# A change to a kernel

A Trainium2 kernel in raw Bass. Each change is traced through the code before it is run; then its result is given, and at the end why.

## The inputs

From the reference program:

~~~python
D_MODEL = 1024
BATCH = 1
SEQ = 512
DEPTH = 1
D_RWKV = D_MODEL
RWKV_HEAD = 64
RWKV_HEADS = D_RWKV // RWKV_HEAD
LORA_W = 64
LORA_A = 64
LORA_G = 128
DECAY_SCALE = math.exp(-0.5)
GN_EPS = 64e-5
D_CONV = D_MODEL
CONV_WIDTH = 31
N_EXPERTS = 64
TOP_K = 8
N_GROUPS = 8
TOPK_GROUPS = 4
D_EXPERT = 256
D_SHARED = 256
ROUTED_SCALE = 2.5
MOE_BLOCK = 1024
N_BRANCH = 2
LN_EPS = 1e-5
RW_SPLITS = (D_RWKV, D_RWKV, D_RWKV, LORA_W, LORA_W, LORA_A, LORA_A, LORA_G)
RW_COLS = sum(RW_SPLITS)
P_TOTAL = RW_COLS + 2 * D_CONV + N_BRANCH * D_MODEL
kernel_name = "hybrid_rwkv7_conformer_moe_encoder"
_drawn_inputs = setup_inputs
def setup_inputs(seed: int = 0) -> dict:
    key = jax.random.key(seed)
    ks = iter(jax.random.split(key, 48))
    L, D, E, F, Fs = DEPTH, D_MODEL, N_EXPERTS, D_EXPERT, D_SHARED
    beta = (8.0 * DEPTH) ** -0.25
    nrm = lambda shape, s: jax.random.normal(next(ks), shape, jnp.float32) * s
    uni = lambda shape, lo, hi: jax.random.uniform(next(ks), shape, jnp.float32, lo, hi)
    gain = lambda shape: 1.0 + nrm(shape, 0.05)
    return {
        "x": nrm((BATCH, SEQ, D), 1.0),
        "c": nrm((BATCH, D), 1.0),
        "ada_w": nrm((L, D, 6 * D), 0.5 * D ** -0.5),
        "ada_b": nrm((L, 6 * D), 0.02),
        "w_in": nrm((L, D, P_TOTAL), D ** -0.5),
        "shift_mu": uni((L, 2, RW_COLS), 0.0, 0.5),
        "w0": uni((L, 2, D_RWKV), -5.0, 1.0),
        "w_up": nrm((L, 2, LORA_W, D_RWKV), 0.1),
        "a0": nrm((L, 2, D_RWKV), 0.2),
        "a_up": nrm((L, 2, LORA_A, D_RWKV), 0.5 * LORA_A ** -0.5),
        "g_up": nrm((L, LORA_G, D_RWKV), LORA_G ** -0.5),
        "k_k": 0.85 + nrm((L, D_RWKV), 0.05),
        "k_a": gain((L, D_RWKV)),
        "r_k": nrm((L, RWKV_HEADS, RWKV_HEAD), 0.1),
        "lnx_w": gain((L, D_RWKV)),
        "lnx_b": nrm((L, D_RWKV), 0.02),
        "conv_w": nrm((L, CONV_WIDTH, D_CONV), CONV_WIDTH ** -0.5),
        "conv_b": nrm((L, D_CONV), 0.02),
        "cnorm_w": gain((L, D_CONV)),
        "cnorm_b": nrm((L, D_CONV), 0.02),
        "cpw_w": nrm((L, D_CONV, D), beta * D_CONV ** -0.5),
        "cpw_b": nrm((L, D), 0.02),
        "gate_b": nrm((L, N_BRANCH, D), 0.1),
        "w_o": nrm((L, D, D), beta * D ** -0.5),
        "ln1_w": gain((L, D)),
        "ln1_b": nrm((L, D), 0.02),
        "router_w": nrm((L, D, E), D ** -0.5),
        "router_b": nrm((L, E), 0.01),
        "exp_gate": nrm((L, E, D, F), D ** -0.5),
        "exp_up": nrm((L, E, D, F), D ** -0.5),
        "exp_down": nrm((L, E, F, D), beta * F ** -0.5),
        "sh_gate": nrm((L, D, Fs), D ** -0.5),
        "sh_up": nrm((L, D, Fs), D ** -0.5),
        "sh_down": nrm((L, Fs, D), beta * Fs ** -0.5),
        "ln2_w": gain((L, D)),
        "ln2_b": nrm((L, D), 0.02),
    }
def setup_inputs(seed=0):
    import zlib
    import numpy as np
    out = dict(_drawn_inputs(seed))
    spreads = {}
    factors = {'lnx_b': 2.804, 'conv_b': 2.867, 'cnorm_b': 3.016, 'ln2_b': 2.943, 'cnorm_w': 2.823}
    for name, (base, spread) in spreads.items():
        noise = np.random.default_rng([zlib.crc32(name.encode()), seed]).standard_normal(out[name].shape)
        drawn = base * np.exp(spread * noise) if base else spread * noise
        out[name] = __import__('jax').numpy.asarray(drawn.astype(out[name].dtype))
    for name, factor in factors.items():
        out[name] = (out[name] * factor).astype(out[name].dtype)
    return out
~~~

## The kernel

This version passes the check below. Parts that the changes do not touch are left out, as marked.

~~~python
from contextlib import ExitStack
import math
import concourse.bass as bass
from concourse import mybir
F32 = mybir.dt.float32
I32 = mybir.dt.int32
F32R = mybir.dt.float32r
ALU = mybir.AluOpType
ACT = mybir.ActivationFunctionType
AX_X = mybir.AxisListType.X
P = 128
T = 512
D = 1024
KC = D // P
TT = T // P
# ... lines 16 to 36 left out
    def wait(self, but=0):
# ... lines 38 to 51 left out
    def sb(self, name, shape, dt=F32):
        return self.ctx.enter_context(self.nc.sbuf_tensor(f"{self.stage}_{name}", list(shape), dt))
# ... lines 54 to 59 left out
C = 64
# ... lines 61 to 65 left out
    def keep(ap, base, pattern, mult, op=ALU.is_ge):
        ch(nc.gpsimd.affine_select(out=ap, in_=ap, compare_op=op, fill=0.0, base=base, pattern=pattern,
                                   channel_multiplier=mult))
# ... lines 69 to 108 left out
def modulation_and_norm(nc, g, x, c, ada_w, ada_b, shift_mu, conv_w, conv_b, cnorm_w, cnorm_b, cpw_b, gate_b,
                        w0, a0, k_k, k_a, r_k, lnx_w, lnx_b, w_in):
    with ExitStack() as ctx:
# ... lines 112 to 118 left out
        xs = s.sb("x", [P, TT, D])
# ... lines 120 to 124 left out
        lo = g["lo"][:].rearrange("p a t -> p (a t)")
# ... lines 126 to 128 left out
        mv = s.sb("mv", [P, TT, 2])
        std = s.sb("std", [P, TT])
        rstd = s.sb("rstd", [P, TT])
# ... lines 132 to 136 left out
        x_in, c_in, w_high = s.sem("x_in"), s.sem("c_in"), s.sem("w_high")
# ... lines 138 to 140 left out
        silu_done, mod_done, var_done, std_done, xn_done, tp_done, tp_used, dve, masks = (s.sem(n) for n in (
            "silu_done mod_done var_done std_done xn_done tp_done tp_used dve masks".split()))
        rows_in, rows_turned, rows_read = s.sem("rows_in"), s.sem("rows_turned"), s.sem("rows_read")
# ... lines 144 to 147 left out
        def _(sp):
            sp.dma_start(ccol[:], columns(c[0])).then_inc(c_in, 16)
            sp.dma_start(xs[:], x[0].rearrange("(n p) d -> p n d", p=P)).then_inc(x_in, 16)
# ... lines 151 to 159 left out
        def _(act):
            def load_rows(to, at, vec):
                n = vec.shape[0]
                act.dma_start(to[at:at + n], vec).then_inc(rows_in, 16)
# ... lines 164 to 167 left out
            act.dma_start(cwr, conv_w[0]).then_inc(rows_in, 16)
# ... lines 169 to 183 left out
            nc.scalar.activation(std[:], mv[:, :, 1], ACT.Sqrt, bias=g["eps"][:, 0:1]).then_inc(std_done, 1)
            def high(n):
                act.wait_ge(w_pre[n], 16)
                nc.scalar.activation(g["w_hi"][:, n], g["w"][:, n], ACT.Copy).then_inc(w_high, 1)
            for n in range(2):
                high(n)
            for k in range(KC):
                act.wait_ge(tp_used, k + 1)
                nc.scalar.activation(g["u_hi"][:, k], u1[:, k], ACT.Copy).then_inc(tp_high, 1)
# ... lines 193 to 197 left out
        def _(pe):
            def turn(k):
                for t in range(TT):
                    ins = nc.tensor.transpose(tp[k % 4][:, t * P:(t + 1) * P], xn[:, t, k * P:(k + 1) * P], g["ident"][:])
                ins.then_inc(tp_done, 1)
            pe.wait_ge(rows_in, 16 * ROW_LOADS)
# ... lines 204 to 240 left out
        def _(v):
# ... lines 242 to 262 left out
            v.wait_ge(x_in, 16)
# ... lines 264 to 267 left out
            for t in range(TT):
                nc.vector.bn_aggr(mv[:, t, :], stats[:, t, :, :]).then_inc(var_done, 1)
            v.wait_ge(std_done, 1)
            ch(nc.vector.reciprocal(rstd[:], std[:]))
            for t in range(TT):
                nc.vector.tensor_scalar(xn[:, t, :], xs[:, t, :], mv[:, t, 0:1], rstd[:, t:t + 1],
                                        ALU.subtract, ALU.mult).then_inc(xn_done, 1)
# ... lines 275 to 280 left out
            def u_of(h):
# ... lines 282 to 286 left out
                for k in range(4 * h, 4 * h + 4):
                    v.wait_ge(tp_done, k + 1)
# ... lines 289 to 312 left out
RAW, SPLIT, BANKS_P, N_ST = 5, 4, 5, 4
# ... lines 314 to 334 left out
def projections_and_conv(nc, g, ada_w, ada_b, w_in, cpw_w, w_up, a_up):
    with ExitStack() as ctx:
# ... lines 337 to 343 left out
        lo, inb0, wst0, GC, kk0, kd0, sq0, par = (g[n] for n in ("lo", "inb0", "wst0", "GC", "kk0", "kd", "sq", "par"))
        QRI, KB = [g["QRI0"], g["QRI1"]], [g["KB0"], g["KB1"]]
# ... lines 346 to 362 left out
        bank = [s.ps(f"bank{i}") for i in range(BANKS_P)]
# ... lines 364 to 371 left out
        S = {n: s.sem(n) for n in names}
# ... lines 373 to 383 left out
        def _(sp):
# ... lines 385 to 399 left out
            def load_scan():
# ... lines 401 to 403 left out
                for j in (0, 2):
                    sp.dma_start(lo[:, j], g["lora"][j]).then_inc(S["lora_in"], 16)
                for d in range(2):
                    sp.dma_start(lo[HEADS[1 - d], 1], g["lora"][1, HEADS[d]]).then_inc(S["lora_in"], 16)
# ... lines 408 to 414 left out
            sp.dma_start(brow[:], ada_b[0, 2 * D:].rearrange("(r p) -> r p", p=MG)).then_inc(S["brow_in"], 16)
            for n in range(RAW, N + RAW + 3):
# ... lines 417 to 429 left out
                if m == N_U:
                    sp.wait_ge(S["mrow_done"], 1)
                    sp.dma_start(g["mod"][0, 2 * D:].rearrange("(r p) -> r p", p=MG), mrow[:]).then_inc(S["mod_out"], 16)
# ... lines 433 to 436 left out
        def _(pool):
# ... lines 438 to 440 left out
            def decay_and_rate(d):
# ... lines 442 to 451 left out
                nc.gpsimd.tensor_tensor(tw[d], Ls[d], tw[d], ALU.subtract).then_inc(S["edone"], 1)
# ... lines 453 to 544 left out
        def _(act):
            def high(n):
# ... lines 547 to 549 left out
                nc.scalar.activation(w_hi[:, n % SPLIT], w[:, n % RAW], ACT.Copy).then_inc(S["w_high"], 1)
            def evict(n):
                kind, i = TILES[n]
                src, out = bank[n % BANKS_P][:], taken[n % BANKS_P]
                act.wait_ge(S["tile_done"], n + 1)
                if kind == "hb":
                    if i >= 2:
                        wait_taken(act, n - 3)
                    nc.scalar.activation(sg[:, i % 2], src, ACT.Sigmoid).then_inc(out, 1)
                elif kind == "ga":
                    nc.scalar.activation(wait_stored(act, n), src, ACT.Sigmoid, bias=cols[:, 4, i:i + 1]).then_inc(out, 1)
                elif kind == "gb":
                    nc.scalar.activation(gb[:, i], src, ACT.Sigmoid, bias=cols[:, 5, i:i + 1]).then_inc(out, 1)
                elif kind in RKV or kind == "lora":
                    tile = TILE0[kind] + i
                    nc.scalar.activation(wait_stored(act, n), src, ACT.Copy, scale=mu[:, 2, tile:tile + 1]).then_inc(S["base_done"], 1)
            def read_part(c):
# ... lines 567 to 569 left out
                nc.scalar.activation(part[:, c % 2], pmod[:], ACT.Copy).then_inc(S["part_done"], 1)
# ... lines 571 to 574 left out
            def root():
                act.wait_ge(S["var_done"], 1)
                nc.scalar.activation(rs[:], pstat[:], ACT.Sqrt, bias=g["eps"][:, 0:1]).then_inc(S["std_done"], 1)
# ... lines 578 to 582 left out
            def high_h():
                act.wait_ge(S["tile_done"], N_U)
                for k in range(KC):
                    act.wait_ge(S["silu"], k + 1)
                    nc.scalar.activation(u_hi[:, k], hc[:, k], ACT.Copy).then_inc(S["h_high"], 1)
            ch = Chain(act, S["achain"])
            def squares_kk():
                act.wait_ge(S["inb_in"], 48)
                act.wait_ge(S["mod_done"], KC)
                nc.scalar.activation(kk0, inb0[:, 1], ACT.Copy, scale=par[:, 0, 4:5]).then_inc(S["kk_done"], 1)
# ... lines 593 to 609 left out
            for n in range(N):
# ... lines 611 to 620 left out
                if n == 4 * KC:
                    act.wait_ge(S["lora_in"], 64)
                    nc.scalar.activation(lo[:, 2], lo[:, 2], ACT.Sigmoid).then_inc(S["lo_tanh"], 1)
# ... lines 624 to 628 left out
                if n == E_CONV + 8:
                    nc.scalar.activation(lo[:, 0], lo[:, 0], ACT.Tanh).then_inc(S["lo_tanh"], 1)
# ... lines 631 to 643 left out
        def _(v):
# ... lines 645 to 651 left out
            def evict(n):
                kind, i = TILES[n]
                src, out = bank[n % BANKS_P], taken[n % BANKS_P]
                if kind == "ha":
                    v.wait_ge(S["tile_done"], n + 1)
                    wait_taken(v, n - 1)
                    nc.vector.tensor_tensor(hp[:, i, PAD:PAD + T], src[:], sg[:, i % 2], ALU.mult).then_inc(out, 1)
# ... lines 659 to 665 left out
                elif kind == "cpw":
                    v.wait_ge(S["tile_done"], n + 1)
                    nc.vector.scalar_tensor_tensor(wait_stored(v, n), src[:], cols[:, 3, i:i + 1], gb[:, i],
                                                   ALU.add, ALU.mult).then_inc(out, 1)
            def taps(count):
                for _ in range(count):
# ... lines 672 to 677 left out
                    src = hp[:, k, j:j + T]
# ... lines 679 to 687 left out
            def centre():
                v.wait_ge(S["mean_done"], 1)
                for k in range(KC):
                    nc.vector.tensor_tensor(hc[:, k], hc[:, k], pstat[:], ALU.subtract).then_inc(S["cent"], 1)
# ... lines 692 to 700 left out
            def split_h():
                for k in range(KC):
                    v.wait_ge(S["h_high"], k + 1)
                    nc.vector.tensor_tensor(u_lo[:, k], hc[:, k], u_hi[:, k].bitcast(F32), ALU.subtract).then_inc(S["h_split"], 1)
            for k in range(4, KC):
                nc.vector.tensor_tensor(u_lo[:, k], g["u1T"][:, k], u_hi[:, k].bitcast(F32), ALU.subtract).then_inc(S["u_split"], 1)
# ... lines 707 to 742 left out
def constants(nc, g):
    with ExitStack() as ctx:
# ... lines 745 to 748 left out
        def _(pool):
# ... lines 750 to 754 left out
            nc.gpsimd.memset(g["mean1024"][:], 1.0 / D).then_inc(done, 1)
# ... lines 756 to 769 left out
HEADS = [slice(h * HD, (h + 1) * HD) for h in range(2)]
# ... lines 771 to 802 left out
def rwkv(nc, g, w_up, a_up, g_up):
    uses = UnitUses().use
    with ExitStack() as ctx:
        s = Scope(nc, ctx, "rwkv")
        inb = [g["inb0"], s.sb("inb1", [P, 3, T])]
        lo = g["lo"]
# ... lines 809 to 819 left out
        GC = g["GC"]
        QRI, KB = [g["QRI0"], g["QRI1"]], [g["KB0"], g["KB1"]]
# ... lines 822 to 830 left out
        yf, fsq, rstd, yn = (s.sb(n, [P, T]) for n in ("yf", "fsq", "rstd", "yn"))
# ... lines 832 to 840 left out
        S = {n: s.sem(n) for n in names}
# ... lines 842 to 894 left out
        def _(pool):
# ... lines 896 to 898 left out
            def decay_and_rate(q):
# ... lines 900 to 913 left out
                nc.gpsimd.tensor_tensor(Es[:], Ls[:], lw[:], ALU.subtract).then_inc(S["edone"], 1)
# ... lines 915 to 972 left out
        def _(pe):
# ... lines 974 to 1021 left out
            def turn(key):
                name, J, _ = key
                p, d = divmod(J, 2)
                if name == "TV":
                    pe.wait_ge(in_ready[p % 2], 48 * (p // 2 + 1))
                o = begin(key)
                for i in range(QUAD):
                    ns = slice(2 * i, 2 * i + 2)
                    src = {"TV": inb[p % 2][:, 2, i * P:(i + 1) * P], "TQ": flat(QRI[d][:, 0, ns]), "TK": flat(KB[d][:, 0, ns]),
                           "TB": flat(KB[d][:, 1, ns])}[name]
                    ins = nc.tensor.transpose(o[:, 0, i * P:(i + 1) * P], src, g["ident"][:])
                end(ins, key)
# ... lines 1034 to 1081 left out
            def sums(J, at):
# ... lines 1083 to 1085 left out
                for i in range(QUAD):
                    for h in range(2):
                        n, c = QUAD * h + i, 2 * i + of_y
                        cs, ks = slice(c * C, (c + 1) * C), HEADS[of_y]
# ... lines 1090 to 1092 left out
                    for h in range(2):
# ... lines 1094 to 1096 left out
                        cs, ks = slice(c * C, (c + 1) * C), HEADS[of_s]
# ... lines 1098 to 1115 left out
            def fill(J, at):
                for key in fills(J, at):
# ... lines 1118 to 1125 left out
                    else:
                        {"TV": turn, "TQ": turn, "TK": turn, "TB": turn, "MV": values, "GB": gram, "GK": gram, "ZW": low_rank, "SS": norm_kk, "BO": bonus, "G": gate, "MEAN": mean,
# ... lines 1128 to 1157 left out
        def _(act):
            ch = Chain(act, S["achain"])
            def copied(key, dst, src, scale=1.0):
                now_read(nc.scalar.activation(dst, src, ACT.Copy, scale=scale), key)
            def squares(p):
                act.wait_ge(in_ready[p % 2], 48 * (p // 2 + 1))
                nc.scalar.activation(kk[p % 2][:], inb[p % 2][:, 1], ACT.Copy, scale=par[:, p, 4:5]).then_inc(S["kk_done"], 1)
# ... lines 1165 to 1184 left out
            def turned(J, j):
# ... lines 1186 to 1188 left out
                nc.scalar.activation(Tts[J % 2][:].rearrange("p n t -> p (n t)"), tbank[:], ACT.Copy).then_inc(S["tt_ready"], 1)
            def by_head(o):
                return o[:, 0].rearrange("p (i h t) -> p h i t", i=QUAD, h=2)
            def next_state(J, n):
                c = order(J % 2)[n]
                act.wait_ge(S["s_full"], 7 * J + n + 1)
                nc.scalar.activation(Sb[:, (n + 1) % 2], sbank[:, c * C:(c + 1) * C], ACT.Copy,
# ... lines 1196 to 1199 left out
            def root(key):
                o = wait_full(act, key)
                now_read(nc.scalar.activation(nrm[:], o[:, 0], ACT.Sqrt) if key[0] == "SS" else
                         nc.scalar.activation(rstd[:], o[:, 0], ACT.Sqrt, bias=g["eps"][:, 1:2]), key)
            def fill(J, at):
                for key in fills(J, at):
                    name, n, k = key
                    if name in ("SS", "VAR"):
                        root(key)
                    elif name == "Z" and k < NCH - 1:
                        next_state(n, k)
                    elif name == "AC":
                        o = wait_full(act, key)
                        ch.mark(nc.scalar.activation(AC[:, 0:QUAD].rearrange("p u a t -> p (u a t)"), o[:, 0], ACT.Copy))
# ... lines 1214 to 1236 left out
            for J in range(JOBS):
# ... lines 1238 to 1240 left out
                for j in range(1, STEPS + 1):
                    fill(J, f"A{j}")
                    turned(J, j)
# ... lines 1244 to 1249 left out
            ch.mark(nc.scalar.activation(AC[:, 0:QUAD].rearrange("p u a t -> p (u a t)"), o[:, 0], ACT.Copy))
# ... lines 1251 to 1255 left out
            root(("VAR", PAIRS - 1, 0))
        @block.vector
        def _(v):
# ... lines 1259 to 1267 left out
            def inverse_deviation(p, quarter):
                wait_read(v, ("VAR", p, 0))
                cs = slice(quarter * P, (quarter + 1) * P)
                ch.mark(nc.vector.reciprocal(rstd[:, cs], rstd[:, cs]))
# ... lines 1272 to 1291 left out
            def natural(src):
                nc.vector.transpose(Tn[:].rearrange("p n t -> p (n t)"), src).then_inc(S["tn_ready"], 1)
# ... lines 1294 to 1301 left out
            def centre(key):
                o = wait_full(v, key)
                now_read(nc.vector.tensor_tensor(yf[:], yf[:], o[:, 0], ALU.subtract), key)
                wait_read(v, key)
                v.sem_inc(S["cent"], 1)
            def merge(p, part):
                if part == 0:
                    ch.wait()
                    ch(nc.vector.tensor_tensor(yn[:], yf[:], rstd[:], ALU.mult))
# ... lines 1311 to 1323 left out
            def read_out(key):
                d = key[1] % 2
                o = wait_full(v, key)
                for a in range(2):
                    ins = nc.vector.tensor_tensor(RP[:, :, a].rearrange("p (i b) t -> p b i t", b=2),
                                                  QRI[d][:, 1 + a].rearrange("p (i b) t -> p b i t", b=2),
                                                  o[:].rearrange("p b (i a t) -> p b i a t", i=QUAD, a=2)[:, :, :, a], ALU.subtract)
# ... lines 1331 to 1380 left out
E = 64
F_EXP = 256
# ... lines 1383 to 1387 left out
MAX_BLOCKS = (T * TOP_K - E) // P + E
SLOTS = 2
# ... lines 1390 to 1392 left out
BIG = 1e30
NO_ROW = 65536
GRP, GCOLS = 3, 4
FIRST_OWN, OWN = 7, 4
ON_PE = 5
def row_of(vec):
    return vec.partition_broadcast(P)
def mix_and_route(nc, g, x, w_o, ln1_w, ln1_b, router_w, router_b, sh_gate, sh_up, sh_down):
    with ExitStack() as ctx:
        s = Scope(nc, ctx, "mix")
        wo = s.sb("wo", [P, KC, D])
        rows = s.sb("rows", [P, 5, D])
# ... lines 1405 to 1411 stand in the diff
        rw = s.sb("rw", [P, KC, E])
        rb = s.sb("rb", [P, E])
        shw = s.sb("shw", [P, KC, 2, F_EXP])
        hT = g["u1T"][:, 0:2]
        hs = s.sb("hs", [P, 2, T])
        sc = s.sb("sc", [P, TT, E])
        sel = s.sb("sel", [P, TT, E])
        m8 = s.sb("m8", [P, TT, GROUPS, 8])
        gsx = s.sb("gsx", [P, TT, 12])
        t8 = s.sb("t8", [P, TT, 8])
        gr = s.sb("gr", [P, TT, 12])
        er = s.sb("er", [P, TT, E])
# ... lines 1424 to 1426 left out
        ones = s.sb("ones", [P, P])
        before = s.sb("before", [P, P])
        upto = s.sb("upto", [P, P])
        iob = s.sb("iob", [E, E])
        cnt = s.sb("cnt", [E, 3])
        rk = s.sb("rk", [P, TT, E])
        rest = s.sb("rest", [P, TT, E])
        place = s.sb("place", [P, P])
        cols = s.sb("cols", [P, TT, GRP * GCOLS])
        nb = s.sb("nb", [E, 1])
        nbr = s.sb("nbr", [E, P])
# ... lines 1438 to 1447 stand in the diff
        block = ctx.enter_context(nc.Block())
        @block.sync
        def _(sp):
            for k in range(KC):
                sp.dma_start(wo[:, k], w_o[0, k * P:(k + 1) * P]).then_inc(wo_in[k], 16)
            sp.dma_start(xs[:], x[0].rearrange("(n p) d -> p n d", p=P)).then_inc(x_in, 16)
            mod = g["mod"][0]
            for n, vec in enumerate((mod[2 * D:3 * D], ln1_w[0], ln1_b[0], mod[4 * D:5 * D], mod[3 * D:4 * D])):
                sp.dma_start(rows[:, n], row_of(vec)).then_inc(rows_in, 16)
            sp.dma_start(rw[:], router_w[0].rearrange("(k p) n -> p k n", p=P)).then_inc(rt_in, 16)
            sp.dma_start(rb[:], row_of(router_b[0])).then_inc(rt_in, 16)
            sp.dma_start(shw[:, :, 0], sh_gate[0].rearrange("(k p) n -> p k n", p=P)).then_inc(sh_in, 16)
            sp.dma_start(shw[:, :, 1], sh_up[0].rearrange("(k p) n -> p k n", p=P)).then_inc(sh_in, 16)
            for t in range(TT):
                sp.wait_ge(u2_ready, t + 1)
                sp.dma_start(g["u2d"][t * P:(t + 1) * P], xs[:, t]).then_inc(u2_out, 16)
            sp.wait_ge(mixed, TT)
            sp.dma_start(g["shd"], sh_down[0].rearrange("(c p) n -> p c n", p=P)).then_inc(shd_in, 16)
            sp.wait_ge(u2_out, 16 * TT)
            sp.wait_ge(shd_in, 16)
        @block.gpsimd
        def _(pool):
# ... lines 1470 to 1475 left out
            nc.gpsimd.affine_select(out=before[:], in_=before[:], compare_op=ALU.is_gt, fill=0.0, base=0,
                                    pattern=[[1, P]], channel_multiplier=-1).then_inc(consts, 1)
            nc.gpsimd.affine_select(out=upto[:], in_=upto[:], compare_op=ALU.is_ge, fill=0.0, base=0,
                                    pattern=[[1, P]], channel_multiplier=-1).then_inc(consts, 1)
            nc.gpsimd.iota(iob[:], pattern=[[1, E]], base=0, channel_multiplier=0,
                           allow_small_or_imprecise_dtypes=True).then_inc(consts, 1)
            nc.gpsimd.iota(place[:], pattern=[[1, P]], base=1, channel_multiplier=0,
                           allow_small_or_imprecise_dtypes=True).then_inc(cols_set, 1)
            for n, step in ((0, 1), (GCOLS, TOP_K)):
                nc.gpsimd.iota(cols[:, :, n], pattern=[[0, TT]], base=0, channel_multiplier=step,
                               allow_small_or_imprecise_dtypes=True).then_inc(cols_set, 1)
                nc.gpsimd.iota(cols[:, :, n + 1], pattern=[[step * P, TT]], base=0, channel_multiplier=0,
                               allow_small_or_imprecise_dtypes=True).then_inc(cols_set, 1)
                nc.gpsimd.memset(cols[:, :, n + 2], -float(NO_ROW)).then_inc(cols_set, 1)
            pool.wait_ge(cols_set, 7)
# ... lines 1491 to 1537 stand in the diff
                ins = nc.tensor.matmul(bank[2][0:E, 0:1], A[:, t], ones[:, 0:1], start=(t == 0), stop=(t == TT - 1))
            ins.then_inc(cnt_done, 1)
            for t in range(TT):
                o = bank[3][:, t * E:(t + 1) * E]
# ... lines 1542 to 1563 stand in the diff
        @block.vector
        def _(v):
            ch = Chain(v, dve)
            v.wait_ge(rows_in, 80)
# ... lines 1568 to 1602 stand in the diff
                    ch.mark(nc.vector.max(m8[:, t, q], sel[:, t, q * PER_GROUP:(q + 1) * PER_GROUP]))
                ch.wait()
                ch(nc.vector.tensor_tensor(gsx[:, t, 4:12], m8[:, t, :, 0], m8[:, t, :, 1], ALU.add))
                ch(nc.vector.max(t8[:, t], gsx[:, t]))
                ch(nc.vector.match_replace(gr[:, t], t8[:, t], gsx[:, t], -BIG))
                ch(nc.vector.tensor_scalar(gr[:, t], gr[:, t], -BIG / 2, -BIG, ALU.is_gt, ALU.mult))
                gv = gr[:, t, 4:12].unsqueeze(2).broadcast_to([P, GROUPS, PER_GROUP])
                ch(nc.vector.tensor_tensor(sel[:, t].rearrange("p (q n) -> p q n", q=GROUPS),
                                           sel[:, t].rearrange("p (q n) -> p q n", q=GROUPS), gv, ALU.add))
                ch(nc.vector.max(t8[:, t], sel[:, t]))
                ch(nc.vector.match_replace(er[:, t], t8[:, t], sel[:, t], -3e38))
                ch(nc.vector.tensor_scalar(A[:, t], er[:, t], -2e38, None, ALU.is_lt))
                v.sem_inc(a_ready, 1)
                ch(nc.vector.tensor_tensor(wgt[:, t], sc[:, t], A[:, t], ALU.mult))
                ch(nc.vector.tensor_reduce(ws[:, t:t + 1], wgt[:, t], AX_X, ALU.add))
# ... lines 1618 to 1623 stand in the diff
                nc.vector.tensor_tensor(hT[:, f], hs[:, f], bank[5 + 2 * f][:], ALU.mult).then_inc(up_read, 1)
            v.wait_ge(mixed, TT)
            shared_product(0)
            v.wait_ge(cnt_done, 1)
            for j in range(3):
                ch.mark(nc.vector.tensor_scalar(cnt[:, j:j + 1], bank[2][0:E, 0:1], float(P * (j + 1)), None, ALU.is_gt))
            ch.wait()
            ch(nc.vector.tensor_reduce(nb[:], cnt[:], AX_X, ALU.add))
            v.sem_inc(nb_ready, 1)
            for t in range(TT):
                v.wait_ge(pos_done, TT)
                nc.vector.scalar_tensor_tensor(g["pos"][:, :, t], bank[3][:, t * E:(t + 1) * E], 1.0, A[:, t],
# ... lines 1636 to 1638 left out
            ch.mark(nc.vector.tensor_tensor(own(0), rk[:], A[:], ALU.subtract))
            ch(nc.vector.tensor_copy(own(1), wgt[:]))
            ch(nc.vector.tensor_tensor(rest[:], wgt[:], own(1), ALU.subtract))
            ch(nc.vector.tensor_copy(own(2), rest[:]))
            ch.mark(nc.vector.tensor_tensor(own(3), rest[:], own(2), ALU.subtract))
# ... lines 1644 to 1646 left out
            ch(nc.vector.tensor_copy(ci[:], bank[0][0:E, 0:1]))
# ... lines 1648 to 1652 left out
            ch.mark(nc.vector.tensor_scalar(g["table"][0:1, E:NBT], bank[1][0:1, 0:OVER], float(E - 1), None, ALU.min))
            ch.mark(nc.vector.tensor_scalar(g["table"][0:1, NBT:NBT + 1], bank[1][0:1, P:P + 1], float(E - 1), None, ALU.add))
            ch(nc.vector.tensor_tensor(g["c0"][:, E:NBT], place[:, 0:OVER], bank[1][:, E:E + OVER], ALU.subtract))
            ch(nc.vector.tensor_scalar(g["c0"][:, E:NBT], g["c0"][:, E:NBT], float(P), None, ALU.mult))
def moe(nc, g, exp_gate, exp_up, exp_down, ln2_w, ln2_b):
    with ExitStack() as ctx:
        s = Scope(nc, ctx, "moe")
        raw = [s.sb(f"raw{p}", [P, 2, KC, F_EXP]) for p in range(SLOTS)]
        w_hi = [s.sb(f"w_hi{p}", [P, KC, 2, F_EXP], F32R) for p in range(SLOTS)]
        w_lo = [s.sb(f"w_lo{p}", [P, KC, 2, F_EXP], F32R) for p in range(SLOTS)]
        wd = [s.sb(f"wd{p}", [P, 2, D]) for p in range(SLOTS)]
        xg = [s.sb(f"xg{p}", [P, D]) for p in range(SLOTS)]
        x_hi, x_lo = (s.sb(n, [P, KC, P], F32R) for n in ("x_hi", "x_lo"))
        S_ = s.sb("S", [P, TT, P], BF16)
# ... lines 1667 to 1669 left out
        y = [s.sb(f"y{p}", [P, D]) for p in range(SLOTS)]
        val = s.sb("val", [P, NBT, GRP])
        idx = [s.sb(f"idx{p}", [P, 1], I32) for p in range(SLOTS)]
        sidx = [s.sb(f"sidx{p}", [P, 1], I32) for p in range(SLOTS)]
# ... lines 1674 to 1677 left out
        g_in, u_in, d_in, gathered, scattered = ([s.sem(f"{n}{p}") for p in range(SLOTS)] for n in (
            "g_in", "u_in", "d_in", "gathered", "scattered"))
        (s_built, i_done, i_ready, x_zero, x_turned, x_high, x_split, w_high, w_split, h_done, silu_done, hm_done,
         h_turned, h_read, d_done, y0_read, y1_read, dch, held, rows_in, y_zero) = (s.sem(n) for n in (
             "s_built i_done i_ready x_zero x_turned x_high x_split w_high w_split h_done silu_done hm_done "
             "h_turned h_read d_done y0_read y1_read dch held rows_in y_zero").split())
# ... lines 1684 to 1699 left out
        def _(sp):
# ... lines 1701 to 1708 left out
            for n, vec in enumerate((g["mod"][0][5 * D:6 * D], ln2_w[0], ln2_b[0])):
                sp.dma_start(g["last_rows"][:, n], row_of(vec)).then_inc(rows_in, 16)
# ... lines 1711 to 1730 left out
            sp.wait_ge(rows_in, 48)
        @block.gpsimd
        def _(pool):
            def gather(b, q):
                hold(pool, i_ready, b + 1, held)
                pool.indirect_dma_start(out=xg[q][:], out_offset=None, in_=g["u2d"][:],
                                        in_offset=bass.IndirectOffsetOnAxis(ap=idx[q][:, 0:1], axis=0),
                                        bounds_check=T - 1, oob_is_err=False).then_inc(gathered[q], 16)
            def scatter_rows(q):
                pool.indirect_dma_start(out=g["ybuf"][:], out_offset=bass.IndirectOffsetOnAxis(ap=sidx[q][:, 0:1], axis=0),
                                        in_=y[q][:], in_offset=None, bounds_check=T * TOP_K - 1, oob_is_err=False) \
# ... lines 1742 to 1746 left out
            for q in range(SLOTS):
                nc.gpsimd.memset(xg[q][:], 0.0).then_inc(x_zero, 1)
                nc.gpsimd.memset(y[q][:], 0.0).then_inc(y_zero, 1)
                nc.gpsimd.memset(sidx[q][:], T * TOP_K).then_inc(y_zero, 1)
            pool.wait_ge(x_zero, SLOTS)
            for q in range(SLOTS):
                gather(q, q)
            pool.wait_ge(y_zero, 2 * SLOTS)
            for q in range(SLOTS):
# ... lines 1756 to 1774 left out
        def _(pe):
# ... lines 1776 to 1788 left out
            def hidden(b, p):
# ... lines 1790 to 1797 left out
                ins.then_inc(h_done, 1)
# ... lines 1799 to 1839 left out
        def _(act):
            def high(b, p, n):
                act.wait_ge(g_in[p], 16 * (n + 1))
                act.wait_ge(u_in[p], 16 * (n + 1))
                for c in range(4):
                    ks = slice(2 * c, 2 * c + 2)
                    nc.scalar.activation(w_hi[p][:, ks].rearrange("p k w f -> p w k f"), raw[p][:, :, ks], ACT.Copy) \
                       .then_inc(w_high, 1)
            def read_x(b):
                for h in range(2):
                    act.wait_ge(x_turned, 2 * b + h + 1)
                    nc.scalar.activation(x_hi[:, 4 * h:4 * h + 4], pX[h][:].rearrange("p (k t) -> p k t", k=4), ACT.Copy) \
                       .then_inc(x_high, 1)
            def silu(b):
                act.wait_ge(h_done, b + 1)
                nc.scalar.activation(hs[:], pH[:, 0:F_EXP], ACT.Silu).then_inc(silu_done, 1)
            def read_hidden(b):
                act.wait_ge(h_turned, b + 1)
                nc.scalar.activation(hT[:], pT[:, 0:2 * P].rearrange("p (f t) -> p f t", f=2), ACT.Copy).then_inc(h_read, 1)
            def read_y(b, q, n):
# ... lines 1860 to 1862 left out
                nc.scalar.activation(y[q][:, 0:512], pY[0][:], ACT.Copy, scale=val[:, bass.ds(b, 1), 2]).then_inc(y0_read, 1)
# ... lines 1864 to 1883 left out
        def _(v):
            ch = Chain(v, dch)
            def match(b, q):
                e = expert(v, b)
                ch.mark(nc.vector.tensor_copy(g["rhs"][:, q, :, FIRST_OWN:FIRST_OWN + OWN], g["own"][:, e].rearrange("p a t c -> p (a t) c")))
                ch(nc.vector.tensor_scalar(pos[:], g["pos"][:, e].rearrange("p a t -> p (a t)"),
                                           g["c0"][:, bass.ds(b, 1)], None, ALU.subtract))
# ... lines 1891 to 1896 left out
            def rows(b, q):
# ... lines 1898 to 1900 left out
            def low(b, p):
                for c in range(4):
                    ks = slice(2 * c, 2 * c + 2)
                    v.wait_ge(w_high, 4 * b + c + 1)
                    nc.vector.tensor_tensor(w_lo[p][:, ks].rearrange("p k w f -> p w k f"), raw[p][:, :, ks],
                                            w_hi[p][:, ks].rearrange("p k w f -> p w k f").bitcast(F32), ALU.subtract) \
                      .then_inc(w_split, 1)
            def x_low(b):
                for h in range(2):
                    v.wait_ge(x_high, 2 * b + h + 1)
                    nc.vector.tensor_tensor(x_lo[:, 4 * h:4 * h + 4], pX[h][:].rearrange("p (k t) -> p k t", k=4),
                                            x_hi[:, 4 * h:4 * h + 4].bitcast(F32), ALU.subtract).then_inc(x_split, 1)
# ... lines 1913 to 1915 left out
            def read_y(b, q, n):
# ... lines 1917 to 1919 left out
                nc.vector.tensor_scalar(y[q][:, 512:D], pY[1][:], val[:, bass.ds(b, 1), 2], None, ALU.mult).then_inc(y1_read, 1)
# ... lines 1921 to 1950 left out
            v.wait_ge(rows_in, 48)
            nc.vector.tensor_scalar(g["last_rows"][:, 0], g["last_rows"][:, 0], 1.0, None, ALU.add)
def last_norm(nc, g, out):
    with ExitStack() as ctx:
        s = Scope(nc, ctx, "last")
        rows = g["last_rows"]
# ... lines 1957 to 1959 left out
        mv = s.sb("mv", [P, TT, 2])
        rstd, shift = s.sb("rstd", [P, TT]), s.sb("shift", [P, TT])
        bank = [s.ps(f"bank{i}") for i in range(8)]
        (normed, scaled, last_ready, var_done, std_done, ready, out_ready, stored, dve, summed, paired) = (s.sem(n) for n in (
# ... lines 1964 to 1994 left out
        def _(act):
            for t in range(TT):
                act.wait_ge(var_done, t + 1)
                nc.scalar.activation(rstd[:, t:t + 1], mv[:, t, 1:2], ACT.Sqrt, bias=g["eps"][:, 0:1]).then_inc(std_done, 1)
# ... lines 1999 to 2002 left out
        def _(v):
            ch = Chain(v, dve)
            for t in range(TT):
# ... lines 2006 to 2017 left out
                ch(nc.vector.scalar_tensor_tensor(acc[:, t], g["x1"][:, t], ALPHA, acc[:, t], ALU.mult, ALU.add))
# ... lines 2019 to 2021 left out
                nc.vector.bn_aggr(mv[:, t], st[:, t]).then_inc(var_done, 1)
# ... lines 2023 to 2029 left out
            nc.vector.tensor_tensor(acc[:, t], acc[:, t], rows[:, 2], ALU.add).then_inc(last_ready, 1)
        @block.gpsimd
        def _(pool):
            def shift_rows(t):
                pool.wait_ge(normed, t + 1)
                nc.gpsimd.tensor_tensor(acc[:, t], acc[:, t], rows[:, 1], ALU.mult).then_inc(scaled, 1)
                pool.wait_ge(scaled, t + 1)
                nc.gpsimd.tensor_tensor(acc[:, t], acc[:, t], rows[:, 2], ALU.add).then_inc(out_ready, 1)
# ... lines 2038 to 2049 left out
        def sb(name, shape, dt=F32):
            return ctx.enter_context(nc.sbuf_tensor(name, shape, dt))
# ... lines 2052 to 2090 left out
        g["x1"] = sb("x1", [P, TT, D])
# ... lines 2092 to 2116 left out
~~~

## The check

Each version is built for the chip and then run in the instruction-level simulator with its race detector on. The run must end, and the outputs must be finite and agree with the reference within bounds. A version can fail by a data race, a semaphore race, a deadlock, NaN or inf, wrong values, a read of memory that it has not written, or a refusal by the build. The simulator fills memory that was never written with NaN and refuses most reads of bytes that still belong to an earlier tile. The race detector takes semaphore waits and drains, with what follows from them, as order. Queue order serves between TensorE's matmuls and transposes, except in the row-tile case below; on another engine it does not order a compute instruction's write after an earlier compute instruction's read, whatever the distance. It also counts as data races, when nothing orders them, two engines on one PSUM bank and 32-partition quadrant, reads included; two matmuls from different row tiles of one tiling mode into one bank and quadrant; and two Pool instructions in which different Q7 cores both read or both write the same 16 partitions, the cores being counted from each operand's start partition. A wait on an engine's compute instruction covers its earlier compute instructions. Most reads of SBUF or PSUM bytes last written under another tensor's name are refused, padding included.

## Change 1, to the kernel above

~~~diff
--- before.py
+++ after.py
@@ -1405,7 +1405,6 @@
         xs = s.sb("x", [P, TT, D])
         u2T = s.sb("u2T", [P, KC, T])
         tmp = s.sb("tmp", [P, D])
-        u2n = s.sb("u2n", [P, 2, D])
         st = s.sb("st", [P, 2, 6])
         mv = s.sb("mv", [P, 2])
         rstd = s.sb("rstd", [P, 2 * TT])
@@ -1438,10 +1437,10 @@
         M = s.sb("M", [E, OVER])
         ci = s.sb("ci", [E, 1])
         bank = [s.ps(f"bank{i}") for i in range(8)]
-        (u2_normed, scaled, x_in, rows_in, sh_in, mixed, mix_read, var1, std1, u2_ready, tp_done, tp_read, u2_out, cols_set,
+        (x_in, rows_in, sh_in, mixed, mix_read, var1, std1, u2_ready, tp_done, tp_read, u2_out, cols_set,
          rt_in, h_done, gate_read, up_read, shd_in, sh_silu, logit, score, sel_done, dve, consts, a_ready,
          pos_done, pos_read, cnt_done, nb_ready, ci_done, m_ready, eb_done, x1_out, pc, acc_sem, row1) = (s.sem(n) for n in (
-             """u2_normed scaled x_in rows_in sh_in mixed mix_read var1 std1 u2_ready tp_done tp_read u2_out cols_set
+             """x_in rows_in sh_in mixed mix_read var1 std1 u2_ready tp_done tp_read u2_out cols_set
          rt_in h_done gate_read up_read shd_in sh_silu logit score sel_done dve consts a_ready
          pos_done pos_read cnt_done nb_ready ci_done m_ready eb_done x1_out pc acc_sem row1""").split())
         wo_in = [s.sem(f"wo_in{k}") for k in range(KC)]
@@ -1491,47 +1490,60 @@
             nc.gpsimd.tensor_copy(g["place"][:], place[:]).then_inc(consts, 1)
             for q in range(SLOTS):
                 nc.gpsimd.tensor_copy(g["rhs"][:, q], cols[:]).then_inc(consts, 1)
-            for t in range(TT):
-                pool.wait_ge(u2_normed, t + 1)
-                nc.gpsimd.tensor_tensor(xs[:, t], u2n[:, t % 2], rows[:, 3], ALU.mult).then_inc(scaled, 1)
-                pool.wait_ge(scaled, t + 1)
-                nc.gpsimd.tensor_tensor(xs[:, t], xs[:, t], rows[:, 4], ALU.add).then_inc(u2_ready, 1)
         @block.tensor
         def _(pe):
-            for t in range(TT):
-                for k in range(KC):
+            def mix(t, ks):
+                for k in ks:
                     if t == 0:
                         pe.wait_ge(wo_in[k], 16)
                     for h in range(2):
                         ins = nc.tensor.matmul(bank[2 * t + h][:], g["u1T"][:, k, t * P:(t + 1) * P],
                                                wo[:, k, h * 512:(h + 1) * 512], start=(k == 0), stop=(k == KC - 1))
-                ins.then_inc(mixed, 1)
-            pe.wait_ge(mix_read, 2 * TT)
-            for t in range(TT):
+                if ks[-1] == KC - 1:
+                    ins.then_inc(mixed, 1)
+            def turn(t):
                 pe.wait_ge(u2_ready, t + 1)
                 for h in range(2):
-                    n = 2 * t + h
-                    if n >= 2:
-                        pe.wait_ge(tp_read, n - 1)
+                    if t > 0:
+                        pe.wait_ge(tp_read, 2 * t + h - 1)
                     for k in range(4):
-                        ins = nc.tensor.transpose(bank[n % 2][:, k * P:(k + 1) * P], xs[:, t, (4 * h + k) * P:(4 * h + k + 1) * P],
+                        ins = nc.tensor.transpose(bank[h][:, k * P:(k + 1) * P], xs[:, t, (4 * h + k) * P:(4 * h + k + 1) * P],
                                                   g["ident"][:])
                     ins.then_inc(tp_done, 1)
-            pe.wait_ge(tp_read, 2 * TT)
-            pe.wait_ge(rt_in, 32)
-            for t in range(TT):
+            def router(t):
+                pe.wait_ge(tp_read, 2 * t + 2)
+                pe.wait_ge(mix_read, 4)
+                if t >= 2:
+                    pe.wait_ge(score, t - 1)
                 for k in range(KC):
-                    ins = nc.tensor.matmul(bank[2][:, t * E:(t + 1) * E], u2T[:, k, t * P:(t + 1) * P], rw[:, k],
+                    ins = nc.tensor.matmul(bank[2 + t % 2][:, t * E:(t + 1) * E], u2T[:, k, t * P:(t + 1) * P], rw[:, k],
                                            start=(k == 0), stop=(k == KC - 1))
                 ins.then_inc(logit, 1)
+            def shared_up(f, w, lo, hi):
+                pe.wait_ge(mix_read, 6 + 2 * f)
+                for k in range(KC):
+                    ins = nc.tensor.matmul(bank[4 + 2 * f + w][:, lo:hi], shw[:, k, w, f * P:(f + 1) * P], u2T[:, k, lo:hi],
+                                           start=(k == 0), stop=(k == KC - 1))
+                if hi == T:
+                    ins.then_inc(h_done, 1)
+            early, late, turned = range(KC // 2), range(KC // 2, KC), (TT - 1) * P
+            mix(0, range(KC))
+            mix(1, range(KC))
+            turn(0)
+            pe.wait_ge(rt_in, 32)
+            for t in (2, 3):
+                mix(t, early)
+                router(t - 2)
+                mix(t, late)
+                turn(t - 1)
+            router(2)
             pe.wait_ge(sh_in, 32)
-            def shared_up(f, w):
-                for k in range(KC):
-                    ins = nc.tensor.matmul(bank[4 + 2 * f + w][:], shw[:, k, w, f * P:(f + 1) * P], u2T[:, k],
-                                           start=(k == 0), stop=(k == KC - 1))
-                ins.then_inc(h_done, 1)
+            shared_up(0, 0, 0, turned)
+            turn(3)
+            router(3)
+            shared_up(0, 1, 0, turned)
             for w in range(2):
-                shared_up(0, w)
+                shared_up(0, w, turned, T)
             pe.wait_ge(consts, 4 + SLOTS)
             pe.wait_ge(a_ready, TT)
             for t in range(TT):
@@ -1542,22 +1554,40 @@
                 for i in range(t):
                     nc.tensor.matmul(o, ones[:], A[:, i], start=(i == 0), stop=False)
                 nc.tensor.matmul(o, before[:], A[:, t], start=(t == 0), stop=True).then_inc(pos_done, 1)
-            shared_up(1, 0)
+            shared_up(1, 0, 0, T)
             pe.wait_ge(nb_ready, 1)
             nc.tensor.matmul(bank[0][0:E, 0:1], upto[0:E, 0:E], nb[:], start=True, stop=True).then_inc(ci_done, 1)
-            shared_up(1, 1)
+            shared_up(1, 1, 0, T)
             pe.wait_ge(m_ready, 1)
             nc.tensor.matmul(bank[1][:, 0:OVER], ones[0:E], M[:], start=True, stop=True)
             nc.tensor.matmul(bank[1][:, E:E + OVER], nbr[:], M[:], start=True, stop=True)
             nc.tensor.matmul(bank[1][:, P:P + 1], nbr[:], ones[0:E, 0:1], start=True, stop=True).then_inc(eb_done, 1)
         @block.scalar
         def _(act):
-            for n in range(2 * TT):
+            def root(n):
                 act.wait_ge(var1, n + 1)
                 nc.scalar.activation(rstd[:, n:n + 1], mv[:, 1:2], ACT.Sqrt, bias=g["eps"][:, 0:1]).then_inc(std1, 1)
-            for t in range(TT):
-                act.wait_ge(logit, TT)
-                nc.scalar.activation(sc[:, t], bank[2][:, t * E:(t + 1) * E], ACT.Sigmoid).then_inc(score, 1)
+            def read_turned(t):
+                for h in range(2):
+                    act.wait_ge(tp_done, 2 * t + h + 1)
+                    nc.scalar.activation(u2T[:, 4 * h:4 * h + 4, t * P:(t + 1) * P],
+                                         bank[h][:].rearrange("p (k t) -> p k t", k=4), ACT.Copy).then_inc(tp_read, 1)
+            def scores(t):
+                act.wait_ge(logit, t + 1)
+                nc.scalar.activation(sc[:, t], bank[2 + t % 2][:, t * E:(t + 1) * E], ACT.Sigmoid).then_inc(score, 1)
+            root(0)
+            root(1)
+            read_turned(0)
+            for t in (1, 2):
+                root(2 * t)
+                root(2 * t + 1)
+                scores(t - 1)
+                read_turned(t)
+            root(2 * TT - 2)
+            scores(2)
+            root(2 * TT - 1)
+            read_turned(TT - 1)
+            scores(TT - 1)
             for f in range(2):
                 act.wait_ge(h_done, 2 * f + 1)
                 nc.scalar.activation(hs[:, f], bank[4 + 2 * f][:], ACT.Silu).then_inc(sh_silu, 1)
@@ -1568,35 +1598,28 @@
             ch.mark(nc.vector.tensor_scalar(rows[:, 0], rows[:, 0], 1.0, None, ALU.add))
             ch(nc.vector.tensor_scalar(rows[:, 3], rows[:, 3], 1.0, None, ALU.add))
             v.wait_ge(x_in, 16)
-            def norm(src, dst, n):
+            def norm(src, dst, n, w, b):
                 for h in range(2):
                     ch.mark(nc.vector.bn_stats(st[:, h], src[:, h * 512:(h + 1) * 512]))
                 ch.wait()
                 nc.vector.bn_aggr(mv[:], st[:]).then_inc(var1, 1)
+                v.wait_ge(var1, n + 1)
+                ch(nc.vector.scalar_tensor_tensor(tmp[:], src, mv[:, 0:1], w, ALU.subtract, ALU.mult))
                 v.wait_ge(std1, n + 1)
                 ch(nc.vector.reciprocal(rstd[:, n:n + 1], rstd[:, n:n + 1]))
-                return nc.vector.tensor_scalar(dst, src, mv[:, 0:1], rstd[:, n:n + 1], ALU.subtract, ALU.mult)
-            for t in range(TT):
+                return nc.vector.scalar_tensor_tensor(dst, tmp[:], rstd[:, n:n + 1], b, ALU.mult, ALU.add)
+            def mixed_rows(t):
                 v.wait_ge(mixed, t + 1)
+                if t > 0:
+                    v.wait_ge(u2_ready, t)
                 for h in range(2):
                     hs_ = slice(h * 512, (h + 1) * 512)
                     nc.vector.tensor_tensor(tmp[:, hs_], bank[2 * t + h][:], rows[:, 0, hs_], ALU.mult).then_inc(mix_read, 1)
                 v.wait_ge(mix_read, 2 * t + 2)
                 ch(nc.vector.scalar_tensor_tensor(xs[:, t], xs[:, t], ALPHA, tmp[:], ALU.mult, ALU.add))
-                ch(norm(xs[:, t], tmp[:], 2 * t))
-                ch(nc.vector.tensor_tensor(tmp[:], tmp[:], rows[:, 1], ALU.mult))
-                ch(nc.vector.tensor_tensor(g["x1"][:, t], tmp[:], rows[:, 2], ALU.add))
-                if t >= 2:
-                    v.wait_ge(u2_ready, t - 1)
-                norm(g["x1"][:, t], u2n[:, t % 2], 2 * t + 1).then_inc(u2_normed, 1)
-            for n in range(2 * TT):
-                t, h = n // 2, n % 2
-                v.wait_ge(tp_done, n + 1)
-                nc.vector.tensor_copy(u2T[:, 4 * h:4 * h + 4, t * P:(t + 1) * P],
-                                      bank[n % 2][:].rearrange("p (k t) -> p k t", k=4)).then_inc(tp_read, 1)
-            v.wait_ge(rt_in, 32)
-            v.wait_ge(consts, 4 + SLOTS)
-            for t in range(TT):
+                ch(norm(xs[:, t], g["x1"][:, t], 2 * t, rows[:, 1], rows[:, 2]))
+                norm(g["x1"][:, t], xs[:, t], 2 * t + 1, rows[:, 3], rows[:, 4]).then_inc(u2_ready, 1)
+            def route(t):
                 v.wait_ge(score, t + 1)
                 ch(nc.vector.tensor_tensor(sel[:, t], sc[:, t], rb[:], ALU.add))
                 for q in range(GROUPS):
@@ -1618,6 +1641,16 @@
                 ch(nc.vector.reciprocal(ws[:, t:t + 1], ws[:, t:t + 1]))
                 ch.mark(nc.vector.tensor_scalar(wgt[:, t], wgt[:, t], ws[:, t:t + 1], ROUTED_SCALE, ALU.mult, ALU.mult))
                 ch.mark(nc.vector.tensor_tensor_scan(rk[:, t], ones[:, 0:E], A[:, t], 0.0, ALU.mult, ALU.add))
+            mixed_rows(0)
+            mixed_rows(1)
+            v.wait_ge(rt_in, 32)
+            v.wait_ge(consts, 4 + SLOTS)
+            route(0)
+            mixed_rows(2)
+            route(1)
+            mixed_rows(3)
+            route(2)
+            route(3)
             def shared_product(f):
                 v.wait_ge(h_done, 2 * f + 2)
                 v.wait_ge(sh_silu, f + 1)
~~~

### Trace

Step 1. Hunks in order.
- Storage: `u2n` goes (8 KiB per partition). Semaphores `u2_normed` and `scaled` go from both the tuple and the name string.
- Pool: the loop that made `xs` from `u2n` goes, and with it the Pool's increments of `u2_ready`.
- Tensor: `mix`, `turn`, `router`, `shared_up` are interleaved. Logits go to `bank[2 + t % 2]`, transposes to `bank[h]`. `shared_up` takes a column range.
- Second tensor hunk: `shared_up(1, w, 0, T)`.
- Scalar: `root`, `read_turned` (was on Vector) and `scores` in a fixed order.
- Vector: `norm` becomes two `scalar_tensor_tensor`; `mixed_rows` and `route` are interleaved.

Step 2. Names. Both lists lose the same two leading names, so the zip stays aligned. The printed uses of `u2n`, `u2_normed` and `scaled` in this function are all removed. Pool still raises `consts`, and its printed instructions there wait on nothing from other engines except its own `cols_set`.

Step 3. Arithmetic of `norm`. `scalar_tensor_tensor(tmp[:], src, mv[:, 0:1], w, ALU.subtract, ALU.mult)` gives (src − mean)·w. The second gives tmp·rstd + b. For n = 2t, w and b are rows 1 and 2 (`ln1_w`, `ln1_b`). For n = 2t+1 they are rows 3 and 4; the DMA list puts mod[4D:5D] in row 3 and mod[3D:4D] in row 4, and row 3 gets its +1 earlier under `ch`. This equals the removed sequence. Operands are fp32 SBUF with `[P, 1]` scalars, legal on Vector.

Step 4. Are the reused Vector buffers ordered without help from queue order?
- `st`: `bn_stats` of n+1 overwrites what `bn_aggr` of n read; `v.wait_ge(var1, n + 1)` closes it.
- `mv`: ACT reads column 1 in `root(n)`, and `v.wait_ge(std1, n + 1)` precedes the next `bn_aggr`. Vector's own read of column 0 is under `ch`.
- `tmp` inside one t: product read by the `xs` update under `ch`, then overwritten by norm n = 2t; the write of `x1` is under `ch(norm(...))`, so norm 2t+1 may overwrite it.
- `tmp` across t: the last read of t−1 is the instruction raising `u2_ready`, and `mixed_rows(t)` has `v.wait_ge(u2_ready, t)`. That wait also serves the in-place write `xs[:, t]`, whose earlier readers were both waited for (`var1` and `ch`).
- `rstd[:, n]` is written by ACT, inverted after `std1`, read after `ch`.

Step 5. Does u2 reach its readers? `xs[:, t]` is written with `.then_inc(u2_ready, 1)`, once per t, by Vector alone. Sync waits `t + 1` before its DMA, PE waits `t + 1` in `turn`. Nobody writes that slice afterwards. Values 1..4 match.

Step 6. Run for deadlock.
- PE: mix(0), mix(1) give `mixed` 2; turn(0) waits `u2_ready` 1. Vector mixed_rows(0): var1 1, ACT root(0), var1 2, root(1), `u2_ready` 1. ACT then needs `tp_done` 1 and 2, which turn(0) supplies; `tp_read` 2.
- Vector mixed_rows(1): var1 3 and 4 meet root(2) and root(3); `u2_ready` 2, `mix_read` 4. ACT scores(0) needs `logit` 1. PE: mix(2, early), router(0) needs `tp_read` 2 and `mix_read` 4: both reached. `logit` 1, `score` 1, route(0) runs.
- Middle: PE mix(2, late) gives `mixed` 3; turn(1) needs `u2_ready` 2 and `tp_read` 1, 2. ACT read_turned(1) gives `tp_read` 4. Vector mixed_rows(2) pairs with root(4), root(5); `u2_ready` 3. PE mix(3, early), router(1) with `tp_read` 4, `logit` 2; ACT scores(1); Vector route(1).
- Last: `mixed` 4, turn(2) with `u2_ready` 3, read_turned(2) gives `tp_read` 6. Vector mixed_rows(3) raises var1 7; root(6). scores(2) stands before root(7): it needs `logit` 3 from router(2), which needs `tp_read` 6 and `score` 1, neither dependent on root(7). Then root(7), `u2_ready` 4. PE shared_up(0,0) needs `mix_read` 6; turn(3) `u2_ready` 4; router(3) `tp_read` 8 and `score` 2. scores(3), route(2), route(3) follow. No cycle appears.

Step 7. PSUM banks. Could turn(0) overwrite banks 0 and 1 while Vector reads the mix? `u2_ready` 1 follows Vector's wait for `mix_read` 2. Later turns: h = 0 waits `tp_read` 2t−1, the ACT read of bank 0 for t−1; h = 1 waits 2t, that of bank 1. Both exact.
Banks 2 and 3: router(0) and router(1) come after `mix_read` 4. router(2) on bank 2 waits `score` 1 (scores(0) read bank 2); router(3) on bank 3 waits `score` 2. After router(2), the next PE write to bank 2 is the count, behind `a_ready` 4, which follows every score. Bank 3's position matmuls stand behind the same wait.
Banks 4 and 5: `mix_read` 6 covers both halves of t = 2. Banks 6 and 7: f = 1 gives 8. Bank 0 is reused for `ci` after router(3)'s `tp_read` 8.

Step 8. Written bits. `shared_up(0, w, 384, 512)` starts a group in a bank whose columns 0:384 are complete. The Trainium skill's PSUM page says `first_mm` clears bits over the bank and not data, so the finished sums survive. The second range fills its own columns. For `mix(2, early)` cut by router(0), the open groups lie in banks 4 and 5 while router starts in bank 2; in the next trip they are banks 6 and 7 against 3, with turns in 0 and 1. No start lands on an open group.

Step 9. Coverage of `u2T`. router(t) reads columns of block t after `tp_read` 2t+2. shared_up(0,0,0,384) reads blocks 0 to 2; router(2) had waited for 6. The 384:512 part follows router(3)'s wait for 8. All eight k are filled: h = 0 writes 0..3, h = 1 writes 4..7.

Step 10. `h_done`. Only `hi == T` increments: bank 4, bank 5, then 6 and 7, values 1..4 as before. ACT's Silu at 1 reads bank 4 while PE may write bank 5: separate banks. Vector reads bank 5 at 2.
`hT` overlays `u1T`; `v.wait_ge(mixed, TT)` remains before the first product, and the fourth `mixed` is on the final matmul because `ks[-1] == KC - 1` holds only for `late` or the full range.

Step 11. Loads and constants. route(0) follows `rt_in` 32 and `consts` 6; PE waits `rt_in` before router(0) and `sh_in` before shared_up. Sync issues these DMAs before its `u2_ready` waits, so nothing is held back. The marked writes left at the end of `route` touch `wgt` and `rk`, not `tmp`, `st` or `mv`. Chain's own body is left out; here it is used in the same forms.

Step 12. Weighing. No race, cycle or stale read was met. The riskiest new access is `mixed_rows(t)` overwriting `tmp` while the previous norm's final instruction may still read it; `v.wait_ge(u2_ready, t)` closes it. Next is the alternate bank of `router`, closed by `pe.wait_ge(score, t - 1)`. The forecast is a pass, with what doubt remains resting on lines left out.

Verdict before the run: it passes the check (chance of passing: 92 in 100).

### Result

The version passed the check. It also gave the right result on a Trainium2 chip.

## Why change 1 passed

A near version failed with a data race:

~~~text
RaceCondition: Single-core race (core 0)
WRITE(mix_tmp) without proper synchronization with prior op READ(mix_tmp) which is DVE instruction #874, but this WRITE is only synchronized with DVE instructions through #873.
[cut]
~~~

From that version to this one:

~~~diff
--- before.py
+++ after.py
@@ -1611,4 +1611,6 @@
             def mixed_rows(t):
                 v.wait_ge(mixed, t + 1)
+                if t > 0:
+                    v.wait_ge(u2_ready, t)
                 for h in range(2):
                     hs_ = slice(h * 512, (h + 1) * 512)
~~~

The deciding place is `tmp`. The old second norm, `norm(g["x1"][:, t], u2n[:, t % 2], 2 * t + 1)`, never touched it. The last reader of `tmp` in a row tile was `ch(nc.vector.tensor_tensor(g["x1"][:, t], tmp[:], rows[:, 2], ALU.add))`, which the `ch` form covered. The new `norm` parks its product in `tmp`, so the last reader is now the instruction that raises `u2_ready`, which is not under `ch`.

The next write of `tmp` is `nc.vector.tensor_tensor(tmp[:, hs_], bank[2 * t + h][:], ...)` in `mixed_rows(t)`. Its wait on `mixed` concerns TensorE only, and the check does not let Vector queue order place a write after an earlier read. `v.wait_ge(u2_ready, t)` waits for exactly that reader, row tile t−1.

The near version lacks only these two lines. Its message names a WRITE of `mix_tmp` against a READ by DVE #874, ordered only through #873. That is likely t = 1, where `mixed_rows(0)` and `mixed_rows(1)` stand back to back; before t = 2 and t = 3, the waits inside `route` cover the reader. The message does not name the writer. The rule comes from the check's statement and the message.

The trace in hindsight. The forecast was right. Step 4 decided it: it names the reader that raises `u2_ready` and the wait that covers it. One claim there is false: "That wait also serves the in-place write `xs[:, t]`". In `mixed_rows(t)`, `u2_ready` at t is raised by row tile t−1; slice t is kept by `ch.wait()` after `bn_stats` and by `ch` on its later readers. The recounted values in steps 6, 7 and 10 agree with the code. The pass settles, for the simulator, the doubt over `tmp`, the bank alternation and the deadlock run; the chip gave the right result too. Step 11 leaned on `Chain`, whose body is left out.

To carry over. When a helper on Vector starts using a scratch tile that its caller also writes in the next trip, find the new last reader of that tile and check that a wait or an explicit drain before the next trip's first write covers that reader, as a wait on the reader's own semaphore or on a later Vector compute instruction does.
